# Starting products before the norm's statistics: per-group input load, and TensorE's square sums moved behind the first product of each norm

A Trainium2 kernel in raw Bass, reviewed for correctness before it was run.

## The reference

~~~python
import math
import jax, jax.numpy as jnp
from jax import lax
import numpy as np
D_MODEL = 1024
BATCH = 1
SEQ = 1024
DEPTH = 2
DEC_BATCH = 8
DEC_SEQ = 4
PAST_LEN = 1024
PAGE_SIZE = 128
N_A = max(1, DEPTH // 2)
N_B = DEPTH - N_A
A_KDIM = 128
A_HEADS = D_MODEL // A_KDIM
A_VDIM = D_MODEL // A_HEADS
A_HK = A_HEADS * A_KDIM
A_HV = A_HEADS * A_VDIM
HGRN_CHUNK = 64
SB_HEAD_DIM = 64
SB_HEADS = D_MODEL // SB_HEAD_DIM
SB_HD = SB_HEADS * SB_HEAD_DIM
SB_BLOCK = 128
SB_BIAS_INIT = -6.0
D_FF = ((8 * D_MODEL // 3 + 255) // 256) * 256
PLE_DIM = 256
EPS = 1e-6
kernel_name = "yoco_hgrn2_stickbreaking_step"
def rmsnorm(x, g):
    xf = x.astype(jnp.float32)
    y = xf * lax.rsqrt(jnp.mean(xf * xf, axis=-1, keepdims=True) + EPS)
    return y.astype(x.dtype) * g
def swiglu(xn, w_in, w_out):
    gu = xn @ w_in
    gate, up = gu[..., :D_FF], gu[..., D_FF:]
    return (jax.nn.silu(gate) * up) @ w_out
def ple_add(h, p, g, w_pe, w_pg):
    gate = jax.nn.sigmoid(rmsnorm(h, g) @ w_pg)
    return (p @ w_pe) * gate
def hgrn2_chunk_step(S, xs):
    q, k, lf, v = xs
    C = q.shape[1]
    G = jnp.cumsum(lf, axis=1)
    causal = jnp.tril(jnp.ones((C, C), dtype=bool))[None, :, :, None, None]
    diff = G[:, :, None] - G[:, None, :]
    dec = jnp.exp(jnp.where(causal, diff, -jnp.inf))
    att = jnp.einsum('bthk,bshk,btshk->bhts', q, k, dec)
    intra = jnp.einsum('bhts,bshv->bthv', att, v)
    inter = jnp.einsum('bthk,bhkv->bthv', q * jnp.exp(G), S)
    g_last = G[:, -1]
    k_dec = k * jnp.exp(g_last[:, None] - G)
    S_new = jnp.exp(g_last)[..., None] * S + jnp.einsum('bshk,bshv->bhkv', k_dec, v)
    return S_new, intra + inter
def hgrn2_mix(xn, S0, w_in, lb, g_onorm, w_o):
    B, L, _ = xn.shape
    proj = xn @ w_in
    q = proj[..., :A_HK]
    f = proj[..., A_HK:2 * A_HK]
    i = proj[..., 2 * A_HK:2 * A_HK + A_HV]
    og = proj[..., 2 * A_HK + A_HV:]
    q = jax.nn.silu(q.astype(jnp.float32)).reshape(B, L, A_HEADS, A_KDIM)
    fg = lb + (1.0 - lb) * jax.nn.sigmoid(f.astype(jnp.float32))
    lf = jnp.log(fg).reshape(B, L, A_HEADS, A_KDIM)
    kk = (1.0 - fg).reshape(B, L, A_HEADS, A_KDIM)
    v = i.astype(jnp.float32).reshape(B, L, A_HEADS, A_VDIM)
    C = HGRN_CHUNK if L % HGRN_CHUNK == 0 else L
    n = L // C
    def to_chunks(a):
        return a.reshape(B, n, C, A_HEADS, a.shape[-1]).transpose(1, 0, 2, 3, 4)
    S_fin, o = lax.scan(hgrn2_chunk_step, S0.astype(jnp.float32),
                        (to_chunks(q), to_chunks(kk), to_chunks(lf), to_chunks(v)))
    o = o.transpose(1, 0, 2, 3, 4).reshape(B, L, A_HEADS, A_VDIM)
    o = o * lax.rsqrt(jnp.mean(o * o, axis=-1, keepdims=True) + EPS)
    o = o * g_onorm.reshape(A_HEADS, A_VDIM).astype(jnp.float32)
    o = o.reshape(B, L, A_HV) * jax.nn.silu(og.astype(jnp.float32))
    return o.astype(xn.dtype) @ w_o, S_fin
def sb_block(q, k, v, bias, q_pos, k_pos):
    z = jnp.einsum('bqhd,bkhd->bhqk', q.astype(jnp.float32), k.astype(jnp.float32)) / math.sqrt(SB_HEAD_DIM)
    z = z + bias.astype(jnp.float32)[None, :, None, None]
    mask = (k_pos[None, :] < q_pos[:, None])[None, None]
    log_1mb = jnp.where(mask, jax.nn.log_sigmoid(-z), 0.0)
    tail = lax.cumsum(log_1mb, axis=3, reverse=True) - log_1mb
    log_a = jnp.where(mask, jax.nn.log_sigmoid(z) + tail, -jnp.inf)
    a = jnp.exp(log_a)
    o = jnp.einsum('bhqk,bkhd->bqhd', a, v.astype(jnp.float32))
    return o.astype(q.dtype)
def sb_attention(q, k, v, bias, q_pos, k_pos):
    B, Tq = q.shape[0], q.shape[1]
    if Tq % SB_BLOCK == 0 and Tq > SB_BLOCK:
        nb = Tq // SB_BLOCK
        qb = q.reshape(B, nb, SB_BLOCK, SB_HEADS, SB_HEAD_DIM).transpose(1, 0, 2, 3, 4)
        pb = q_pos.reshape(nb, SB_BLOCK)
        ob = lax.map(lambda a: sb_block(a[0], k, v, bias, a[1], k_pos), (qb, pb))
        return ob.transpose(1, 0, 2, 3, 4).reshape(B, Tq, SB_HEADS, SB_HEAD_DIM)
    return sb_block(q, k, v, bias, q_pos, k_pos)
def trunk(x, p, state_a, past_k, past_v, lbs, w_a_in, g_a_onorm, w_a_o, g_kv, w_kv, w_b_q, w_b_o, sb_bias,
          g_mix, g_ffn, w_ffn_in, w_ffn_out, g_ple, w_ple_in, w_ple_gate, g_final):
    B, L, _ = x.shape
    past_len = 0 if past_k is None else past_k.shape[1]
    q_pos = past_len + jnp.arange(L, dtype=jnp.int32)
    k_pos = jnp.arange(past_len + L, dtype=jnp.int32)
    h = x
    new_states = []
    k_new = v_new = k_all = v_all = None
    for layer in range(DEPTH):
        hn = rmsnorm(h, g_mix[layer])
        if layer < N_A:
            mix, s = hgrn2_mix(hn, state_a[layer], w_a_in[layer], lbs[layer], g_a_onorm[layer], w_a_o[layer])
            new_states.append(s)
        else:
            j = layer - N_A
            q = (hn @ w_b_q[j]).reshape(B, L, SB_HEADS, SB_HEAD_DIM)
            mix = sb_attention(q, k_all, v_all, sb_bias[j], q_pos, k_pos).reshape(B, L, SB_HD) @ w_b_o[j]
        h = h + mix
        h = h + swiglu(rmsnorm(h, g_ffn[layer]), w_ffn_in[layer], w_ffn_out[layer])
        h = h + ple_add(h, p[layer], g_ple[layer], w_ple_in[layer], w_ple_gate[layer])
        if layer == N_A - 1:
            kv = rmsnorm(h, g_kv) @ w_kv
            k_new = kv[..., :SB_HD].reshape(B, L, SB_HEADS, SB_HEAD_DIM)
            v_new = kv[..., SB_HD:].reshape(B, L, SB_HEADS, SB_HEAD_DIM)
            if past_k is None:
                k_all, v_all = k_new, v_new
            else:
                k_all = jnp.concatenate([past_k.astype(k_new.dtype), k_new], axis=1)
                v_all = jnp.concatenate([past_v.astype(v_new.dtype), v_new], axis=1)
    y = rmsnorm(h, g_final)
    return y, jnp.stack(new_states, axis=0), k_new, v_new
def setup_inputs(seed: int = 0) -> dict:
    key = jax.random.key(seed)
    ks = jax.random.split(key, 32)
    n_pages = PAST_LEN // PAGE_SIZE
    n_used = DEC_BATCH * n_pages
    n_pool = n_used + n_used // 4
    f32 = jnp.float32
    def nrm(k, shape, scale=1.0):
        return jax.random.normal(k, shape, f32) * scale
    def gain(k, shape):
        return 1.0 + 0.02 * jax.random.normal(k, shape, f32)
    perm = jax.random.permutation(ks[0], n_pool).astype(jnp.int32)
    page_table = perm[:n_used].reshape(DEC_BATCH, n_pages)
    return {
        "x_prompt": nrm(ks[1], (BATCH, SEQ, D_MODEL)),
        "x_sample": nrm(ks[2], (DEC_BATCH, DEC_SEQ, D_MODEL)),
        "p_prompt": nrm(ks[3], (DEPTH, BATCH, SEQ, PLE_DIM)),
        "p_sample": nrm(ks[4], (DEPTH, DEC_BATCH, DEC_SEQ, PLE_DIM)),
        "state_hgrn": nrm(ks[5], (N_A, DEC_BATCH, A_HEADS, A_KDIM, A_VDIM), 0.3),
        "cache_k": nrm(ks[6], (n_pool, PAGE_SIZE, SB_HEADS, SB_HEAD_DIM)),
        "cache_v": nrm(ks[7], (n_pool, PAGE_SIZE, SB_HEADS, SB_HEAD_DIM)),
        "page_table": page_table,
        "a_lb": nrm(ks[8], (N_A + 1, A_HK), 0.1),
        "w_a_in": nrm(ks[9], (N_A, D_MODEL, 2 * A_HK + 2 * A_HV), D_MODEL ** -0.5),
        "g_a_onorm": gain(ks[10], (N_A, A_HV)),
        "w_a_o": nrm(ks[11], (N_A, A_HV, D_MODEL), A_HV ** -0.5),
        "g_kv": gain(ks[12], (D_MODEL,)),
        "w_kv": nrm(ks[13], (D_MODEL, 2 * SB_HD), D_MODEL ** -0.5),
        "w_b_q": nrm(ks[14], (N_B, D_MODEL, SB_HD), D_MODEL ** -0.5),
        "w_b_o": nrm(ks[15], (N_B, SB_HD, D_MODEL), SB_HD ** -0.5),
        "sb_bias": SB_BIAS_INIT + nrm(ks[24], (N_B, SB_HEADS), 0.1),
        "g_mix": gain(ks[16], (DEPTH, D_MODEL)),
        "g_ffn": gain(ks[17], (DEPTH, D_MODEL)),
        "w_ffn_in": nrm(ks[18], (DEPTH, D_MODEL, 2 * D_FF), D_MODEL ** -0.5),
        "w_ffn_out": nrm(ks[19], (DEPTH, D_FF, D_MODEL), D_FF ** -0.5),
        "g_ple": gain(ks[20], (DEPTH, D_MODEL)),
        "w_ple_in": nrm(ks[21], (DEPTH, PLE_DIM, D_MODEL), PLE_DIM ** -0.5),
        "w_ple_gate": nrm(ks[22], (DEPTH, D_MODEL, D_MODEL), D_MODEL ** -0.5),
        "g_final": gain(ks[23], (D_MODEL,)),
    }
def reference(x_prompt, x_sample, p_prompt, p_sample, state_hgrn, cache_k, cache_v, page_table,
              a_lb, w_a_in, g_a_onorm, w_a_o, g_kv, w_kv, w_b_q, w_b_o, sb_bias, g_mix, g_ffn,
              w_ffn_in, w_ffn_out, g_ple, w_ple_in, w_ple_gate, g_final):
    lbs = jnp.cumsum(jax.nn.softmax(a_lb.astype(jnp.float32), axis=0), axis=0)[:N_A]
    s0_prompt = jnp.zeros((N_A, x_prompt.shape[0], A_HEADS, A_KDIM, A_VDIM), jnp.float32)
    y_prompt, st_prompt, k_prompt, v_prompt = trunk(
        x_prompt, p_prompt, s0_prompt, None, None, lbs, w_a_in, g_a_onorm, w_a_o, g_kv, w_kv,
        w_b_q, w_b_o, sb_bias, g_mix, g_ffn, w_ffn_in, w_ffn_out, g_ple, w_ple_in, w_ple_gate, g_final)
    db, n_pages = page_table.shape
    past_k = cache_k[page_table].reshape(db, n_pages * PAGE_SIZE, SB_HEADS, SB_HEAD_DIM)
    past_v = cache_v[page_table].reshape(db, n_pages * PAGE_SIZE, SB_HEADS, SB_HEAD_DIM)
    y_sample, st_sample, k_sample, v_sample = trunk(
        x_sample, p_sample, state_hgrn, past_k, past_v, lbs, w_a_in, g_a_onorm, w_a_o, g_kv, w_kv,
        w_b_q, w_b_o, sb_bias, g_mix, g_ffn, w_ffn_in, w_ffn_out, g_ple, w_ple_in, w_ple_gate, g_final)
    return (y_prompt, y_sample, st_prompt, st_sample, k_prompt, v_prompt, k_sample, v_sample)
_drawn_inputs = setup_inputs
def setup_inputs(seed=0):
    import zlib
    import numpy as np
    out = dict(_drawn_inputs(seed))
    spreads = {}
    factors = {'g_a_onorm': 5.338,
     'g_kv': 8.235,
     'sb_bias': 64.0,
     'g_mix': 2.714,
     'g_ffn': 3.393,
     'g_ple': 64.0,
     'g_final': 8.468,
     'w_b_q': 8.0,
     'w_b_o': 8.0}
    for name, (base, spread) in spreads.items():
        noise = np.random.default_rng([zlib.crc32(name.encode()), seed]).standard_normal(out[name].shape)
        drawn = base * np.exp(spread * noise) if base else spread * noise
        out[name] = __import__('jax').numpy.asarray(drawn.astype(out[name].dtype))
    for name, factor in factors.items():
        out[name] = (out[name] * factor).astype(out[name].dtype)
    return out
~~~

## The kernel before

This version passed the check below.

Parts that the change does not touch are left out, as marked.

~~~python
from contextlib import ExitStack, contextmanager
import numpy as np
import concourse.bass as bass
from concourse import mybir
F32 = mybir.dt.float32
F32R = mybir.dt.float32r
BF16 = mybir.dt.bfloat16
I32 = mybir.dt.int32
ALU = mybir.AluOpType
ACT = mybir.ActivationFunctionType
AX_X = mybir.AxisListType.X
P = 128
D = 1024
KT = D // P
TP = 1024
NB, QS = 8, 4
TS = NB * QS
T = TP + TS
G = 3
GW = T // G
FF = 2816
FT = FF // P
PLE = 256
PK = PLE // P
HEADS_A = 8
HEADS_B = 16
PAIRS = HEADS_B // 2
HD = 64
NPG = 8
POOLPG = 80
EPS = 1e-6
SLAB = 8 * P
TILES_A = TP // P
LN_FLOOR = 7.6e-10
HALVES = (64, 32, 16, 8, 4)
NL = len(HALVES)
XQ, XK, XQD, XKD = NL, NL + 1, NL + 2, NL + 3
NX = NL + 4
PARTS = ((0, 3), (3, NL + 2), (NL + 2, NX))
GRP = 256
BIG = 1e30
KRING = 4
VRING = 4
N_A = HEADS_A * 6
N_F = FT * 3
N_P = KT * 2
N_KV = 16
N_Q = 8
N_O = 8
BEFORE = N_A + N_F + N_P + N_KV + N_Q
NSLAB = BEFORE + N_O + N_F + N_P
STEPS = 20
PAGE_STEPS = {0: (0, 1), 1: (2, 3), 3: (4, 5), 4: (6, 7)}
SX_STEP = 5
SL_STEP = 9
SA_STEP = 10
SOWN = 5
# ... lines 58 to 66 left out
@contextmanager
def looped(i, reps, **counts):
    for c, k in counts.values():
        c.off = i * k
    start = {n: c.n for n, (c, k) in counts.items()}
    yield
    for n, (c, k) in counts.items():
        assert c.n - start[n] == k, (n, c.n - start[n], k)
        c.n = start[n] + k * reps
        c.off = 0
def turns(eng, reps, peel, **counts):
    for t in range(peel):
        yield t
    with eng.Fori(peel, reps) as i, looped(i - peel, reps - peel, **counts):
        yield i
def wait(eng, sem, value):
# ... lines 83 to 85 left out
def yoco_step(nc, wstream, xT, pT, state, kT_cache, v_cache, table, lbT, gains, g_on, sb_bias,
              yT, st_prompt, st_sample, kT_out, vT_out):
    with ExitStack() as ctx:
        def sb(name, shape, dt=F32):
            return ctx.enter_context(nc.sbuf_tensor(name, shape, dt))
        def sem(name):
            return ctx.enter_context(nc.semaphore(name))
        h_scratch = nc.dram_tensor("h_scratch", [P, KT, T], F32, kind="Internal").ap()
        qT_scratch = nc.dram_tensor("qT_scratch", [D, T], F32, kind="Internal").ap()
        psum = ctx.enter_context(nc.psum_tensor("psum", [P, 8, 512], F32))
# ... lines 96 to 107 left out
        gain = sb("gain", [P, 8, KT])
        gon = sb("gon", [P, HEADS_A])
        lbr = sb("lbr", [P, 2, KT])
        lb = sb("lb", [P, KT])
        omlb = sb("omlb", [P, KT])
        biasB = sb("biasB", [P, HEADS_B])
        c_eps = sb("c_eps", [P, 1])
        c_one = sb("c_one", [P, 1])
        c_epsv = sb("c_epsv", [P, 1])
        WORK = 12900
        work = sb("work", [P, WORK])
        class Carve:
            def __init__(self, place=None, size=WORK):
                self.at, self.place, self.size = 0, work if place is None else place, size
            def take(self, *shape):
                n = int(np.prod(shape))
                v = self.place[:, self.at:self.at + n]
                self.at += n
                assert self.at <= self.size, (self.at, self.size)
                if len(shape) == 2:
                    return v.rearrange("p (a b) -> p a b", a=shape[0])
                if len(shape) == 3:
                    return v.rearrange("p (a b c) -> p a b c", a=shape[0], b=shape[1])
                return v
        s_const = sem("s_const")
        s_cload = sem("s_cload")
        s_xload = sem("s_xload")
        landed = [sem("landed0"), sem("landed1")]
        split_go = sem("split_go")
        split_hi = sem("split_hi")
        w_ready = sem("w_ready")
        w_used = sem("w_used")
        unit_done = sem("unit_done")
        unit_free = sem("unit_free")
        xh_done = sem("xh_done")
        x_ready = sem("x_ready")
        sq_done = sem("sq_done")
        ssq_done = sem("ssq_done")
        nsum_done = sem("nsum_done")
        rstd_done = sem("rstd_done")
        dself = sem("dself")
        aself = sem("aself")
        act_in = sem("act_in")
        fg_done = sem("fg_done")
        g_done = sem("g_done")
        d_done = sem("d_done")
        e_done = sem("e_done")
        xg_ready = sem("xg_ready")
        pe_lev = sem("pe_lev")
        lev_free = sem("lev_free")
        att_done = sem("att_done")
        pe_kt = sem("pe_kt")
        kd_tok = sem("kd_tok")
# ... lines 161 to 223 left out
        X = w.take(NX, GRP)
# ... lines 225 to 231 left out
        S = w.take(P)
# ... lines 233 to 269 left out
                         for i in range(3)]
        kn = sb("kn", [P, PAIRS, TS])
        k_hi = [wh[:, e, :] for e in range(2)]
        k_lo = [wl[:, e, :] for e in range(2)]
        q_hl = [ah[:, e, 0:TP] for e in range(2)]
        def kq_raw(e, which):
            return raw[:, which, :] if e == 0 else kq1[:, which, :]
        tbl = sb("tbl", [1, NB * NPG], I32)
        U_A = HEADS_A * 36
        U_F0 = U_A + FT * 30
        U_P0 = U_F0 + KT * 6
        U_KV = U_P0 + 16 * G
        U_Q = U_KV + KT * G
        U_O = U_Q + KT * G
        U_F1 = U_O + FT * 30
        U_P1 = U_F1 + KT * 6
        G_MIX0, G_FFN0, G_PLE0, G_KV, G_MIX1, G_FFN1, G_PLE1, G_FIN = range(8)
        def cols(g):
            return slice(g * GW, (g + 1) * GW)
        def flat(ap):
            return ap.bitcast(F32)
        def vslot(s):
            return vpg[:, s, :] if s < VRING - 1 else vlast
        block = ctx.enter_context(nc.Block())
        @block.sync
        def _(sp):
            sp.dma_start(h[:, :, :], xT.rearrange("(k p) t -> p k t", p=P)).then_inc(s_xload, 16)
            n = Count()
            def load_slab(slot):
                i = n.up()
                wait(sp, w_ready, i - 2)
                src = wstream[bass.ds(i - 1, 1), :, :].rearrange("o p c -> (o p) c")
                sp.dma_start(raw[:, slot, :], src).then_inc(landed[slot], 16)
            load_slab(0)
            load_slab(1)
            with sp.Fori(0, BEFORE // 2 - 1) as i, looped(i, BEFORE // 2 - 1, n=(n, 2)):
                load_slab(0)
                load_slab(1)
            sp.wait_ge(rstd_done, 4 * G)
            sp.wait_ge(x_ready, 4 * G * KT)
            sp.wait_ge(xh_done, 4 * G * KT)
            sp.dma_start(h_scratch, h[:, :, :]).then_inc(h_away, 16)
            sp.dma_start(tbl[0:1, :], table).then_inc(tb_in, 16)
            sp.wait_ge(stg_out[0], 16 * 12)
            sp.wait_ge(stg_out[1], 16 * 12)
            for dst, src in ((qs_, qT_scratch), (kn[:, :, :], kT_out), (vnT, vT_out)):
                sp.dma_start(dst, src.rearrange("(j p) t -> p j t", p=P)[:, :, TP:T]).then_inc(q_in, 16)
            sp.wait_ge(h_away, 16)
            sp.wait_ge(tb_in, 16)
            def page(kind, m, p):
                ring, free, came, dst, src = ((KRING, kpg_free, pg_k, kpg, kT_cache) if kind == "k" else
                                              (VRING, vpg_free, pg_v, vpg, v_cache))
                phys = sp.value_load(tbl[0:1, bass.ds(m, 1)], min_val=0, max_val=POOLPG - 1)
# ... lines 323 to 337 left out
            for m in range(KRING):
                page("k", m, m)
            for j in turns(sp, PAIRS - 1, 1):
                load_v(j)
                for m in range(KRING, NPG):
# ... lines 343 to 361 left out
            rest = (NSLAB - BEFORE) // 2 - 1
            with sp.Fori(0, rest) as i, looped(i, rest, n=(n, 2)):
                load_slab(0)
                load_slab(1)
# ... lines 366 to 369 left out
        def _(pool):
# ... lines 371 to 416 left out
            pairs = BEFORE // 2 - 1
            with pool.Fori(0, pairs) as i, looped(i, pairs, n=(n, 2)):
                split(0)
                split(1)
# ... lines 421 to 435 left out
            did(nc.gpsimd.memset(suf[:, NPG - 1, :], 0.0))
            did(nc.gpsimd.memset(qblk[:, :, :, :], 0.0))
            pool.sem_inc(maskd, 1)
            pool.wait_ge(pe_z, 16 * PAIRS)
            rest = (NSLAB - BEFORE) // 2
            with pool.Fori(0, rest) as i, looped(i, rest, n=(n, 2)):
                split(0)
                split(1)
        @block.scalar
        def _(act):
            own, sqs, nsums = Count(), Count(), Count()
            units = Count()
            def did(ins):
                ins.then_inc(aself, 1)
                act.wait_ge(aself, own.up())
            act.dma_start(gain[:, :, :], gains).then_inc(s_cload, 16)
            act.dma_start(gon[:, :], g_on).then_inc(s_cload, 16)
            act.dma_start(lbr[:, :, :], lbT).then_inc(s_cload, 16)
            act.dma_start(biasB[:, :], sb_bias.broadcast_to([P, HEADS_B])).then_inc(s_cload, 16)
            act.wait_ge(s_cload, 64)
            act.wait_ge(s_const, 5)
            act.wait_ge(dself, 1)
            did(nc.scalar.activation(omlb[:, :], lb[:, :], ACT.Sigmoid, scale=-1.0))
            did(nc.scalar.activation(lb[:, :], lb[:, :], ACT.Sigmoid))
            def norm(gi):
                for g in range(G):
                    for k in range(KT if gi is not None else 0):
                        nc.scalar.activation(xh[:, k, cols(g)], h[:, k, cols(g)], ACT.Copy,
                                             scale=gain[:, gi, k:k + 1]).then_inc(xh_done, 1)
                    i = sqs.up()
                    wait(act, ssq_done, i - 1)
                    nc.scalar.activation(sq, h[:, :, cols(g)], ACT.Square).then_inc(sq_done, 1)
                for g in range(G):
                    act.wait_ge(nsum_done, nsums.up())
                    did(nc.scalar.activation(rstd[:, cols(g)], bank[4 + g][:, 0:GW], ACT.Ln,
                                             bias=c_eps[:, 0:1], scale=1.0 / D))
                    nc.scalar.activation(rstd[:, cols(g)], rstd[:, cols(g)], ACT.Exp, scale=-0.5)\
                        .then_inc(rstd_done, 1)
            act.wait_ge(s_xload, 16)
            norm(G_MIX0)
            forget, decays, exponents, kts, outs, osums, vts, states, heads, vtoks, ons = [Count() for _ in range(11)]
            def group_exps(width, levels):
                for lo, hi in PARTS if levels else PARTS[1:]:
                    act.wait_ge(d_done, exponents.up())
                    lo = lo if levels else max(lo, XQ)
                    nc.scalar.activation(X[:, lo:hi, 0:width], X[:, lo:hi, 0:width], ACT.Exp).then_inc(e_done, 1)
            def tile_copies(rows, at, fresh):
                i = kts.up()
                act.wait_ge(pe_kt, i)
                wait(act, pe_u, i - 1)
                nc.scalar.activation(kdt[0:rows, :], bank[5][0:rows, 0:P], ACT.Copy).then_inc(kd_tok, 1)
                act.wait_ge(pe_o, outs.up())
                if fresh:
                    wait(act, on_done, ons.up() - 1)
                nc.scalar.activation(o_s[:, at:at + rows], bank[7][:, at:at + rows], ACT.Copy).then_inc(o_copied, 1)
            def output_rms(width):
                act.wait_ge(pe_osum, osums.up())
                did(nc.scalar.activation(orst[:, 0:width], bank[7][:, GRP:GRP + width], ACT.Ln,
                                         bias=c_eps[:, 0:1], scale=1.0 / P))
                nc.scalar.activation(orst[:, 0:width], orst[:, 0:width], ACT.Exp, scale=-0.5).then_inc(orstd_done, 1)
            def v_copies():
                for c in range(TILES_A + 1):
                    rows = P if c < TILES_A else TS
                    act.wait_ge(pe_vt, vts.up())
                    nc.scalar.activation(vtok[0:rows, c, :], bank[5 + c % 2][0:rows, 0:P], ACT.Copy)\
# ... lines 501 to 504 left out
            def mix(head):
# ... lines 506 to 516 left out
                for g in range(TP // GRP):
                    tile_copies(P, 0, True)
                    tile_copies(P, P, False)
                    if g < TP // GRP - 1:
                        group_exps(GRP, True)
                    else:
                        group_exps(TS, False)
                    output_rms(GRP)
                tile_copies(TS, 0, True)
# ... lines 526 to 532 left out
            rounds = HEADS_A - 1
            for i in turns(
                    act, rounds, 1, own=(own, 5), fo=(forget, 1), de=(decays, 1), ex=(exponents, 14), kt=(kts, 9),
                    ou=(outs, 9), os=(osums, 5), vt=(vts, 9), st=(states, TILES_A + 2), he=(heads, 1), on=(ons, 5),
                    un=(units, 36)):
                mix(i)
                gate_act_og()
# ... lines 540 to 544 left out
            def gate_groups(func):
                for g in range(G):
                    act.wait_ge(unit_free, units.up())
                    nc.scalar.activation(gate_s[:, cols(g)], gate_s[:, cols(g)], func).then_inc(gate_act, 1)
            def ffn(gi):
                act.wait_ge(unit_free, units.at())
                norm(gi)
                with act.Fori(0, FT // 2) as i, looped(i, FT // 2, un=(units, 60), pr=(prods, 6)):
                    for buf in range(2):
                        gate_groups(ACT.Silu)
                        for g in range(G):
                            act.wait_ge(a_prod, prods.up())
                            nc.scalar.activation(ah[:, buf, cols(g)], up_s[:, cols(g)], ACT.Copy).then_inc(a_hi, 1)
                        units.up(G)
                    units.up(2 * KT * G)
            def ple(gi, layer):
                act.wait_ge(unit_free, units.at())
                act.dma_start(praw, pT[bass.ds(layer, 1), :, :, :].rearrange("o p k t -> (o p) k t")).then_inc(p_in, 16)
                norm(gi)
                act.wait_ge(p_in, 16 * ples.up())
                nc.scalar.activation(ah[:, :, :], praw, ACT.Copy).then_inc(a_hi, 1)
                with act.Fori(0, KT) as i, looped(i, KT, un=(units, 6)):
                    gate_groups(ACT.Sigmoid)
                    units.up(G)
            def staged(dst):
                dst_t = dst.rearrange("(n p) t -> n p t", p=P)
                with act.Fori(0, KT // 2) as i, looped(i, KT // 2, un=(units, 2 * G)):
                    for s in range(2):
                        act.wait_ge(unit_free, units.up(G))
# ... lines 574 to 577 left out
            act.wait_ge(unit_free, units.at())
            norm(G_KV)
            staged(kT_out)
            staged(vT_out)
            act.wait_ge(unit_free, units.at())
            norm(G_MIX1)
            staged(qT_scratch)
            assert units.n == U_Q
# ... lines 586 to 592 left out
            for j in turns(act, PAIRS, 1, own=(own, 16), mi=(mins, 16), la=(las, 16), av=(avs, 16), se=(seqs, 1),
# ... lines 594 to 604 left out
                for it in range(STEPS):
                    if it < 16:
                        L = P * (it // 2 + 1)
# ... lines 608 to 628 left out
                    if 2 <= it < 18:
                        n = it - 2
                        L = min(P * (n // 2 + 1), 512)
# ... lines 632 to 646 left out
            assert units.n == U_P1
            norm(None)
            act.wait_ge(s_out, HEADS_A * 32)
            act.wait_ge(stg_out[0], 16 * 12)
            act.wait_ge(stg_out[1], 16 * 12)
        @block.vector
        def _(dve):
# ... lines 654 to 660 left out
            def evac(dst):
                for g in range(G):
                    dve.wait_ge(unit_done, units.up())
                    nc.vector.tensor_tensor(dst[:, cols(g)], bank[g][:, 0:GW], rstd[:, cols(g)], ALU.mult)\
                        .then_inc(unit_free, 1)
            def add_to_h(n):
                for g in range(G):
                    dve.wait_ge(unit_done, units.up())
                    nc.vector.tensor_tensor(h[:, n, cols(g)], h[:, n, cols(g)], bank[g][:, 0:GW], ALU.add)\
                        .then_inc(unit_free, 1)
            def norm(gi):
                wait(dve, unit_free, units.at())
                for g in range(G):
                    for k in range(KT if gi is not None else 0):
                        dve.wait_ge(xh_done, xhs.up())
                        nc.vector.scalar_tensor_tensor(xl[:, k, cols(g)], h[:, k, cols(g)], gain[:, gi, k:k + 1],
                                                       flat(xh[:, k, cols(g)]), ALU.mult, ALU.subtract)\
                            .then_inc(x_ready, 1)
                    dve.wait_ge(sq_done, sqs.up())
                    nc.vector.tensor_reduce(ssq[:, g, :], sq.rearrange("p k t -> p t k"), AX_X, ALU.add)\
                        .then_inc(ssq_done, 1)
                dve.wait_ge(rstd_done, rst.up(G))
            norm(G_MIX0)
            ins_, exps, levs, us, os_, oc, orst_, heads, vts, gs, souts, fgs, ons = [Count() for _ in range(13)]
            def by_group(ap, at, width, *shape):
# ... lines 686 to 759 left out
            def mix(head, ahead):
# ... lines 761 to 778 left out
                for g in range(TP // GRP):
                    after = ((g + 1) * GRP, GRP, True) if g < TP // GRP - 1 else (TP, TS, False)
                    scores(2 * g)
                    levatt.up()
# ... lines 783 to 821 left out
            rounds = HEADS_A - 1
            for i in turns(
                    dve, rounds, 1, own=(own, 18), un=(units, 36), ins=(ins_, 4), ex=(exps, 15), le=(levs, 17), us=(us, 9),
                    os=(os_, 9), oc=(oc, 9), ors=(orst_, 5), he=(heads, 1), vt=(vts, 9), gs=(gs, 10), fg=(fgs, 1),
                    on=(ons, 5), la=(levatt, 9)):
                mix(i, True)
            mix(rounds, False)
            assert units.n == U_A
            gates, his = Count(), Count()
            def ffn(gi):
                norm(gi)
                with dve.Fori(0, FT // 2) as i, looped(i, FT // 2, un=(units, 60), ga=(gates, 6), hi=(his, 6)):
                    for buf in range(2):
                        evac(gate_s)
                        evac(up_s)
                        dve.wait_ge(unit_free, units.at())
                        for g in range(G):
                            dve.wait_ge(gate_act, gates.up())
                            nc.vector.tensor_tensor(up_s[:, cols(g)], up_s[:, cols(g)], gate_s[:, cols(g)], ALU.mult)\
                                .then_inc(a_prod, 1)
                        for g in range(G):
                            dve.wait_ge(a_hi, his.up())
                            nc.vector.tensor_tensor(al[:, buf, cols(g)], up_s[:, cols(g)], flat(ah[:, buf, cols(g)]),
                                                    ALU.subtract).then_inc(a_ready, 1)
                    for buf in range(2):
                        for n in range(KT):
                            add_to_h(n)
            def ple(gi):
                norm(gi)
                dve.wait_ge(a_hi, his.up())
                nc.vector.tensor_tensor(al[:, :, :], praw, flat(ah[:, :, :]), ALU.subtract).then_inc(a_ready, 1)
                with dve.Fori(0, KT) as n, looped(n, KT, un=(units, 6), ga=(gates, 3), own=(own, 3)):
                    evac(gate_s)
                    for g in range(G):
                        dve.wait_ge(gate_act, gates.up())
                        dve.wait_ge(unit_done, units.up())
                        did(nc.vector.tensor_tensor(gate_s[:, cols(g)], gate_s[:, cols(g)], bank[g][:, 0:GW], ALU.mult))
                        hv = h[:, bass.ds(n, 1), cols(g)].rearrange("p o t -> p (o t)")
                        nc.vector.tensor_tensor(hv, hv, gate_s[:, cols(g)], ALU.add).then_inc(unit_free, 1)
            tiles = Count()
            def stage_tiles(scale):
                for i in turns(dve, KT // 2, 1, un=(units, 2 * G), ti=(tiles, 2)):
                    for s in range(2):
                        t = tiles.up()
                        for g in range(G):
                            dve.wait_ge(unit_done, units.up())
                            if g == 0:
                                wait(dve, stg_out[s], ((tiles.n - 1) // 2) * 16 + tiles.off * 8)
                            nc.vector.scalar_tensor_tensor(stage[:, s, cols(g)], bank[g][:, 0:GW], scale,
                                                           rstd[:, cols(g)], ALU.mult, ALU.mult).then_inc(unit_free, 1)
            ffn(G_FFN0)
            ple(G_PLE0)
            norm(G_KV)
            stage_tiles(1.0)
            stage_tiles(1.0)
            norm(G_MIX1)
            stage_tiles(HD ** -0.5)
            assert units.n == U_Q
# ... lines 880 to 892 left out
            def scores_of(n):
                L = P * (n // 2 + 1)
                return psum[:, 2 * (n % 2):2 * (n % 2) + 2, :].rearrange("p a b -> p (a b)")[:, 0:L]
            for j in turns(dve, PAIRS, 1, own=(own, 32 + SOWN), zs=(zs, 16), sp=(sps, 16), se=(seqs, 1),
# ... lines 897 to 903 left out
                for it in range(STEPS):
# ... lines 905 to 928 left out
                    if 1 <= it < 17:
                        n = it - 1
                        L = P * (n // 2 + 1)
# ... lines 932 to 939 left out
                    if 2 <= it < 18:
                        n = it - 2
                        i = ats.up()
                        if n >= 8:
                            L = P * (n // 2 + 1)
# ... lines 945 to 985 left out
            ple(G_PLE1)
            norm(None)
            for k in range(KT):
                nc.vector.scalar_tensor_tensor(h[:, k, :], h[:, k, :], gain[:, G_FIN, k:k + 1], rstd[:, :],
                                               ALU.mult, ALU.mult).then_inc(y_done, 1)
        @block.tensor
        def _(pe):
            slabs, units, xs, norms = Count(), Count(), Count(), Count()
            mm = nc.tensor.matmul
            def slab():
                pe.wait_ge(w_ready, slabs.up())
                fresh[0] = True
                return (slabs.n - 1) % 2
            fresh = [False]
            def unit_start():
                wait(pe, unit_free, units.up() - G)
            def exact(out, slot, tile, mh, ml, first, last):
                ws = slice(tile * P, (tile + 1) * P)
                ins = mm(out, wh[:, slot, ws], mh, start=first, stop=False)
                if fresh[0]:
                    ins.then_inc(w_used, 1)
                    fresh[0] = False
                mm(out, wh[:, slot, ws], ml, start=False, stop=False)
                return mm(out, wl[:, slot, ws], mh, start=False, stop=last)
            def product_x(n_tiles_k=KT):
                slot = slab()
                for g in range(G):
                    unit_start()
                    for k in range(KT):
                        last = exact(bank[g][:, 0:GW], slot, k, xh[:, k, cols(g)], xl[:, k, cols(g)], k == 0, k == KT - 1)
                    last.then_inc(unit_done, 1)
            def product_a(slot, tile, buf, first=True, last=True):
                for g in range(G):
                    unit_start()
                    exact(bank[g][:, 0:GW], slot, tile, ah[:, buf, cols(g)], al[:, buf, cols(g)], True, True)\
                        .then_inc(unit_done, 1)
            def norm(x=True):
                for g in range(G):
                    pe.wait_ge(ssq_done, norms.up())
                    mm(bank[4 + g][:, 0:GW], ones[:, :], ssq[:, g, :], start=True, stop=True).then_inc(nsum_done, 1)
                if x:
                    pe.wait_ge(x_ready, xs.up(G * KT))
            pe.wait_ge(s_const, 5)
            norm()
            groups, levs, kts, us, outs, heads, sds, ons, vts, atts, osqs, vtk = [Count() for _ in range(12)]
            osum = Count()
            def level_scores(c):
                ts = slice(c % 2 * P, c % 2 * P + P)
                for half, bk in ((0, 3), (1, 4)):
                    wait(pe, lev_free, levs.up() - 2)
                    for l in range(3 * half, 3 * half + 3):
                        lhs, rhs = (X[:, l, ts], X[:, l, ts]) if l < NL else (X[:, XK, ts], X[:, XQ, ts])
                        last = mm(bank[bk][:, (l % 3) * P:(l % 3 + 1) * P], lhs, rhs, start=True, stop=True)
                    last.then_inc(pe_lev, 1)
            def keys_transposed(c, rows):
                at = c % 2 * P
                i = kts.up()
                wait(pe, kd_tok, i - 1)
                nc.tensor.transpose(bank[5][0:rows, 0:P], X[:, XKD, at:at + rows], ident[:, :]).then_inc(pe_kt, 1)
            def tile_output(c):
                at = c % 2 * P
                pe.wait_ge(kd_tok, us.up())
                pe.wait_ge(s_done, sds.up())
                mm(bank[6][:, 0:P], kdt[:, :], vtok[:, c, :], start=True, stop=True).then_inc(pe_u, 1)
                pe.wait_ge(att_done, atts.up())
                wait(pe, o_copied, outs.up() - 1)
                wait(pe, orstd_done, osqs.at())
                o = bank[7][:, at:at + P]
                mm(o, S, X[:, XQD, at:at + P], start=True, stop=False)
                mm(o, vtok[:, c, :], att[:, :], start=False, stop=True).then_inc(pe_o, 1)
            def output_sums(width):
                pe.wait_ge(osq_done, osqs.up())
# ... lines 1058 to 1067 left out
            def mix(ahead):
# ... lines 1069 to 1094 left out
                o = bank[7]
                mm(o[:, 0:TS], vtok[0:TS, TILES_A, :], att[0:TS, 0:TS], start=True, stop=False)
                for b in range(NB):
                    last = mm(o[:, QS * b:QS * b + QS], S0[:, b, :], X[:, XQD, QS * b:QS * b + QS], start=False,
                              stop=(b == NB - 1))
                last.then_inc(pe_o, 1)
                mm(bank[3][:, :], kdt[0:TS, :], vb[:, 0:4, :], start=True, stop=True)
                mm(bank[4][:, :], kdt[0:TS, :], vb[:, 4:8, :], start=True, stop=True).then_inc(pe_u, 1)
                output_sums(TS)
                if ahead:
                    product_x()
                    product_x()
                    v_transposed()
                pe.wait_ge(on_done, ons.up(5))
                for half in range(2):
                    slot = slab()
                    for n in range(4):
                        product_a(slot, n, 0)
            for _ in range(4):
                product_x()
            v_transposed()
            rounds = HEADS_A - 1
            for i in turns(
                    pe, rounds, 1, sl=(slabs, 6), un=(units, 36), gr=(groups, 5), le=(levs, 17), kt=(kts, 9), us=(us, 9),
                    ou=(outs, 9), he=(heads, 1), sd=(sds, 10), on=(ons, 5), vt=(vts, 9), at=(atts, 9), os=(osqs, 5),
                    vk=(vtk, 9)):
                mix(True)
            mix(False)
            ars = Count()
            def ffn():
                norm()
                with pe.Fori(0, FT // 2) as i, looped(i, FT // 2, sl=(slabs, 6), un=(units, 60), ar=(ars, 6)):
                    for _ in range(4):
                        product_x()
                    for buf in range(2):
                        slot = slab()
                        pe.wait_ge(a_ready, ars.up(3))
                        for n in range(KT):
                            product_a(slot, n, buf)
            def ple():
                norm()
                pe.wait_ge(a_ready, ars.up())
                with pe.Fori(0, KT) as i, looped(i, KT, sl=(slabs, 2), un=(units, 6)):
                    product_x()
                    slot = slab()
                    for g in range(G):
                        unit_start()
                        for k in range(PK):
                            last = exact(bank[g][:, 0:GW], slot, k, ah[:, k, cols(g)], al[:, k, cols(g)], k == 0,
                                         k == PK - 1)
                        last.then_inc(unit_done, 1)
            def products(n):
                with pe.Fori(0, n // 2) as i, looped(i, n // 2, sl=(slabs, 2), un=(units, 6)):
                    product_x()
                    product_x()
            ffn()
            ple()
            norm()
            products(16)
            norm()
            products(KT)
            assert units.n == U_Q and slabs.n == BEFORE
            pairs, zs, ats, avs, vpgs = [Count() for _ in range(5)]
            tr = nc.tensor.transpose
            pe.wait_ge(unit_free, units.at())
            pe.wait_ge(q_in, 48)
            for j in range(PAIRS):
                last = tr(bank[4 + j // 4][0:TS, j % 4 * P:(j % 4 + 1) * P], vnT[:, j, :], ident[:, :])
                if j % 4 == 3:
                    last.then_inc(pe_vn, 1)
            pe.wait_ge(vn_done, 2)
            pe.wait_ge(qblk_done, 1)
            pe.wait_ge(maskd, 1)
            for b in turns(pe, PAIRS, 1, pa=(pairs, 1), zs=(zs, 16), at=(ats, 16), av=(avs, 16), vp=(vpgs, 8)):
                seq = pairs.up()
                def sample_scores(pages):
                    for pg in pages:
                        pe.wait_ge(pg_k[pg % KRING], (pg // KRING + 1) * 16 + b * (NPG // KRING * 16))
                        for jj in range(PAIRS):
# ... lines 1174 to 1181 left out
                for it in range(STEPS):
                    if it < 16:
# ... lines 1184 to 1191 left out
                        def score(out, keys, last):
                            mm(out, qq, k_hi[hh][:, keys], start=True, stop=False)
                            mm(out, qq, k_lo[hh][:, keys], start=False, stop=last)
                        for half in range(-(-before // 512)):
                            n = min(512, before - 512 * half)
                            score(bank[2 * hh + half][:, 0:n], slice(512 * half, 512 * half + n), True)
                        out = bank[2 * hh + before // 512][:, before % 512:before % 512 + P]
                        score(out, slice(before, before + P), False)
                        mm(out, ident_b[:, :], negm[:, :], start=False, stop=True).then_inc(pe_z, 1)
                    if 2 <= it < 18:
                        n = it - 2
# ... lines 1203 to 1234 left out
                    if it == SL_STEP - 1:
                        pe.wait_ge(suf_step, (b + 1) * NPG)
                        tail = bank[7].rearrange("p (g c) -> p g c", g=NPG)
                        mm(tail, triP, ssp[:, 0:NPG, :], start=True, stop=False)
                        mm(tail, ones[:, :], suf, start=False, stop=False)
                        mm(tail, ones[0:TS, :], ssp[0:TS, NPG:NPG + 1, :].broadcast_to([TS, NPG, 64]),
                           start=False, stop=True)
                        mm(bank[3][0:TS, 0:64], triP[0:TS, 0:TS], ssp[0:TS, NPG, :], start=True, stop=True)\
                            .then_inc(stail, 1)
                    if SA_STEP < it <= SA_STEP + NPG:
                        pg = it - SA_STEP - 1
                        if pg == 0:
                            pe.wait_ge(sexp, seq)
                            mm(bank[7][:, 0:64], zer, szl[:, 0, :], start=True, stop=False)
                        pe.wait_ge(pg_v[pg % VRING], (pg // VRING + 1) * 16 + b * (NPG // VRING * 16))
                        for jj in range(PAIRS):
                            last = mm(bank[7][:, jj * 8:jj * 8 + 8], vslot(pg % VRING)[:, jj * P:(jj + 1) * P],
                                      szl[:, pg, jj * 8:jj * 8 + 8], start=False, stop=False)
                        last.then_inc(vpg_free, 1)
                        vpgs.up()
                        if pg == NPG - 1:
                            for jj in range(PAIRS):
                                last = mm(bank[7][:, jj * 8:jj * 8 + 8], vn[0:TS, jj * P:(jj + 1) * P],
                                          szl[0:TS, NPG, jj * 8:jj * 8 + 8], start=False, stop=(jj == PAIRS - 1))
                            last.then_inc(sav, 1)
            pe.wait_ge(o_lo, 16 * PAIRS)
            pe.wait_ge(so_done, NB)
            products(N_O)
            ffn()
            ple()
            norm(False)
def kernel(x_prompt, x_sample, p_prompt, p_sample, state_hgrn, cache_k, cache_v, page_table, a_lb, w_a_in,
           g_a_onorm, w_a_o, g_kv, w_kv, w_b_q, w_b_o, sb_bias, g_mix, g_ffn, w_ffn_in, w_ffn_out, g_ple,
           w_ple_in, w_ple_gate, g_final):
    import numpy as _np
    import concourse.bacc as _bacc
    from concourse import mybir as _mybir
    from concourse.bass_utils import run_bass_kernel_spmd as _run
    f32 = _np.float32
    A = lambda a: _np.asarray(a)
    def tall(wt, col):
        return A(wt)[:, col * P:(col + 1) * P].reshape(-1, P, P).transpose(1, 0, 2)
    def wide(wt, row, c0, c1):
        return A(wt)[row * P:(row + 1) * P, c0:c1].reshape(P, -1, P)
    stream = _np.zeros((NSLAB, P, 8, P), f32)
    at = [0]
    def put(s):
        stream[at[0], :, :s.shape[1], :] = s
        at[0] += 1
    wa, wo = A(w_a_in)[0], A(w_a_o)[0]
    def ffn(l):
        wi, wu = A(w_ffn_in)[l], A(w_ffn_out)[l]
        for c in range(0, FT, 2):
            for t in (c, c + 1):
                put(tall(wi, t))
                put(tall(wi, FT + t))
            for t in (c, c + 1):
                put(wide(wu, t, 0, D))
# ... lines 1293 to 1315 left out
    def tokens_T(prompt, sample):
        return _np.concatenate([A(prompt).reshape(TP, -1), A(sample).reshape(TS, -1)]).T
    xT = _np.ascontiguousarray(tokens_T(x_prompt, x_sample))
    pT = _np.stack([tokens_T(A(p_prompt)[l], A(p_sample)[l]).reshape(PK, P, T).transpose(1, 0, 2) for l in range(2)])
    cols_ = lambda v: A(v).reshape(KT, P).T
    gm, gf, gp = A(g_mix), A(g_ffn), A(g_ple)
    gains = _np.stack([cols_(v) for v in (gm[0], gf[0], gp[0], g_kv, gm[1], gf[1], gp[1], g_final)], axis=1)
    ins = {
        "wstream": stream.reshape(NSLAB, P, SLAB),
        "xT": xT,
        "pT": pT,
        "state": A(state_hgrn)[0].transpose(1, 2, 0, 3),
# ... lines 1328 to 1337 left out
    }
    nc = _bacc.Bacc("TRN2", target_bir_lowering=False, num_devices=1)
    arrays, args = {}, {}
    for name, a in ins.items():
        a = _np.ascontiguousarray(a)
        arrays[f"in_{name}"] = a
        args[name] = nc.dram_tensor(f"in_{name}", a.shape, _mybir.dt.from_np(a.dtype), kind="ExternalInput").ap()
    for name, shape in outs.items():
        args[name] = nc.dram_tensor(f"out_{name}", shape, _mybir.dt.float32, kind="ExternalOutput").ap()
# ... lines 1347 to 1358 left out
~~~

## The change

The change shortens the idle time of TensorE at each RMSNorm. The input `h` is loaded in three column groups with a semaphore each, so the first norm can begin on group 0 while the rest is still arriving. On TensorE, `norm()` now only marks that `xh`/`xl` have been renewed. The next `product_x` waits for `x_ready` group by group and issues the square-sum matmuls after its own, since `rstd` is needed only when the product is evacuated. The product loops peel their first trip through `turns` so that these extra instructions stand outside the hardware loop.

~~~diff
--- before.py
+++ after.py
@@ -130,9 +130,9 @@
                     return v.rearrange("p (a b c) -> p a b c", a=shape[0], b=shape[1])
                 return v
         s_const = sem("s_const")
         s_cload = sem("s_cload")
-        s_xload = sem("s_xload")
+        s_xload = [sem(f"s_xload{g}") for g in range(G)]
         landed = [sem("landed0"), sem("landed1")]
         split_go = sem("split_go")
         split_hi = sem("split_hi")
         w_ready = sem("w_ready")
@@ -292,9 +292,11 @@
             return vpg[:, s, :] if s < VRING - 1 else vlast
         block = ctx.enter_context(nc.Block())
         @block.sync
         def _(sp):
-            sp.dma_start(h[:, :, :], xT.rearrange("(k p) t -> p k t", p=P)).then_inc(s_xload, 16)
+            for g in range(G):
+                sp.dma_start(h[:, :, cols(g)], xT.rearrange("(k p) t -> p k t", p=P)[:, :, cols(g)])\
+                    .then_inc(s_xload[g], 16)
             n = Count()
             def load_slab(slot):
                 i = n.up()
                 wait(sp, w_ready, i - 2)
@@ -458,8 +460,10 @@
             did(nc.scalar.activation(omlb[:, :], lb[:, :], ACT.Sigmoid, scale=-1.0))
             did(nc.scalar.activation(lb[:, :], lb[:, :], ACT.Sigmoid))
             def norm(gi):
                 for g in range(G):
+                    if gi == G_MIX0:
+                        act.wait_ge(s_xload[g], 16)
                     for k in range(KT if gi is not None else 0):
                         nc.scalar.activation(xh[:, k, cols(g)], h[:, k, cols(g)], ACT.Copy,
                                              scale=gain[:, gi, k:k + 1]).then_inc(xh_done, 1)
                     i = sqs.up()
@@ -470,9 +474,8 @@
                     did(nc.scalar.activation(rstd[:, cols(g)], bank[4 + g][:, 0:GW], ACT.Ln,
                                              bias=c_eps[:, 0:1], scale=1.0 / D))
                     nc.scalar.activation(rstd[:, cols(g)], rstd[:, cols(g)], ACT.Exp, scale=-0.5)\
                         .then_inc(rstd_done, 1)
-            act.wait_ge(s_xload, 16)
             norm(G_MIX0)
             forget, decays, exponents, kts, outs, osums, vts, states, heads, vtoks, ons = [Count() for _ in range(11)]
             def group_exps(width, levels):
                 for lo, hi in PARTS if levels else PARTS[1:]:
@@ -1010,22 +1013,28 @@
             def product_x(n_tiles_k=KT):
                 slot = slab()
                 for g in range(G):
                     unit_start()
+                    if renewed[0]:
+                        pe.wait_ge(x_ready, xs.up(KT))
                     for k in range(KT):
                         last = exact(bank[g][:, 0:GW], slot, k, xh[:, k, cols(g)], xl[:, k, cols(g)], k == 0, k == KT - 1)
                     last.then_inc(unit_done, 1)
+                if renewed[0]:
+                    renewed[0] = False
+                    square_sums()
             def product_a(slot, tile, buf, first=True, last=True):
                 for g in range(G):
                     unit_start()
                     exact(bank[g][:, 0:GW], slot, tile, ah[:, buf, cols(g)], al[:, buf, cols(g)], True, True)\
                         .then_inc(unit_done, 1)
-            def norm(x=True):
+            renewed = [False]
+            def square_sums():
                 for g in range(G):
                     pe.wait_ge(ssq_done, norms.up())
                     mm(bank[4 + g][:, 0:GW], ones[:, :], ssq[:, g, :], start=True, stop=True).then_inc(nsum_done, 1)
-                if x:
-                    pe.wait_ge(x_ready, xs.up(G * KT))
+            def norm():
+                renewed[0] = True
             pe.wait_ge(s_const, 5)
             norm()
             groups, levs, kts, us, outs, heads, sds, ons, vts, atts, osqs, vtk = [Count() for _ in range(12)]
             osum = Count()
@@ -1122,9 +1131,9 @@
             mix(False)
             ars = Count()
             def ffn():
                 norm()
-                with pe.Fori(0, FT // 2) as i, looped(i, FT // 2, sl=(slabs, 6), un=(units, 60), ar=(ars, 6)):
+                for i in turns(pe, FT // 2, 1, sl=(slabs, 6), un=(units, 60), ar=(ars, 6)):
                     for _ in range(4):
                         product_x()
                     for buf in range(2):
                         slot = slab()
@@ -1133,9 +1142,9 @@
                             product_a(slot, n, buf)
             def ple():
                 norm()
                 pe.wait_ge(a_ready, ars.up())
-                with pe.Fori(0, KT) as i, looped(i, KT, sl=(slabs, 2), un=(units, 6)):
+                for i in turns(pe, KT, 1, sl=(slabs, 2), un=(units, 6)):
                     product_x()
                     slot = slab()
                     for g in range(G):
                         unit_start()
@@ -1143,9 +1152,9 @@
                             last = exact(bank[g][:, 0:GW], slot, k, ah[:, k, cols(g)], al[:, k, cols(g)], k == 0,
                                          k == PK - 1)
                         last.then_inc(unit_done, 1)
             def products(n):
-                with pe.Fori(0, n // 2) as i, looped(i, n // 2, sl=(slabs, 2), un=(units, 6)):
+                for i in turns(pe, n // 2, 1, sl=(slabs, 2), un=(units, 6)):
                     product_x()
                     product_x()
             ffn()
             ple()
@@ -1261,9 +1270,9 @@
             pe.wait_ge(so_done, NB)
             products(N_O)
             ffn()
             ple()
-            norm(False)
+            square_sums()
 def kernel(x_prompt, x_sample, p_prompt, p_sample, state_hgrn, cache_k, cache_v, page_table, a_lb, w_a_in,
            g_a_onorm, w_a_o, g_kv, w_kv, w_b_q, w_b_o, sb_bias, g_mix, g_ffn, w_ffn_in, w_ffn_out, g_ple,
            w_ple_in, w_ple_gate, g_final):
     import numpy as _np
~~~

## The check

The check is the build for the chip, then a run in the instruction-level simulator with its race detector on. The run must end, and the outputs must be finite and agree with the reference within bounds. The ways it can end:

A. it passes
B. a data race: two accesses to the same memory (SBUF, PSUM or DRAM) that nothing orders, a PSUM bank conflict among them
C. a semaphore race: a wait that different increments can meet, or an increment or clear that is not ordered with a wait and can change what the wait sees
D. deadlock or hang: instructions wait on each other for ever, whether the build finds the cycle, the simulator stops, or the run times out
E. NaN or inf turns up in an output or on the way
F. wrong values: finite, but they differ from the reference by more than the check allows
G. a read of memory that was never written or still holds another tile's data, or an access out of bounds
H. the build refuses the kernel: no space, an operand or instruction that the hardware rules do not allow, or a check of the builder such as low-precision accumulation
I. the chip stops the program with an error

## The review, before the run

**Input load.** Each `s_xload[g]` gets 16 from one DMA, and ACT waits `s_xload[g], 16` before it reads `h[:, :, cols(g)]`. DVE reads the same columns only after `xh_done` or `sq_done`, so it is ordered through ACT. The three DMAs write disjoint columns and share no semaphore. Safe.

**xh/xl into TensorE.** DVE raises `x_ready` in order, g outer and k inner. `xs.up(KT)` per group therefore asks for 8, 16, 24, and then continues from 24 at the next norm. ACT's write of `xh` is covered through `xh_done`. Rewriting is held by `act.wait_ge(unit_free, units.at())` and DVE's `wait(dve, unit_free, units.at())`. Safe.

**PSUM.** Products use banks 0 to 2 and square sums use banks 4 to 6. `square_sums` still waits `ssq_done`, which follows every earlier reader of those banks on ACT and DVE. Safe.

**Peeling.** `renewed` is a Python flag, cleared while the peeled trip is traced, so no looped body contains the waits. `xs` and `norms` move only in the peeled trip. `slabs`, `units` and `ars` keep their per-trip counts. `products(N_O)` runs with the flag clear. The final `square_sums()` equals the old `norm(False)`. Safe.

**Does anything TensorE waits for, before its first `product_x`, itself need the square sums?** The square sums used to be issued inside `norm()`; now they come only after a whole `product_x`.

- First mix: `norm()`, then four `product_x`. The first one needs only `w_ready`, `unit_free` and `x_ready`. No cycle.
- `ffn`: `product_x` comes first, and `a_ready` is awaited only after four products. No cycle.
- `products(16)` and `products(KT)`: `product_x` comes first. No cycle.
- `ple`: this one has a wait in between.

TensorE in `ple`:

`norm()` → `pe.wait_ge(a_ready, ars.up())` → `product_x()` → `square_sums()`

`ffn` consumes 11 trips × 6 = 66 of `a_ready`, and DVE gives exactly 66 there. So `ple` waits for 67.

The 67th increment is on DVE's `tensor_tensor(al[:, :, :], praw, ...)`, which stands after DVE's `norm(gi)`. That norm ends in `dve.wait_ge(rstd_done, rst.up(G))`. For the third norm this asks for 9, and `rstd_done` stands at 6.

ACT raises `rstd_done` only after `act.wait_ge(nsum_done, nsums.up())`, asking for 7 while two norms have given 6. The 7th `nsum_done` comes from `square_sums`, behind the `a_ready` wait on TensorE.

The cycle closes: TensorE waits for `a_ready` 67 from DVE, DVE waits for `rstd_done` from ACT, and ACT waits for `nsum_done` from TensorE. A second path closes it too: ACT's copy of `praw` into `ah`, which raises `a_hi`, also stands after ACT's `norm(gi)`.

No other increment can break it. `ssq_done` and `x_ready` do reach 9 and 72, but TensorE never arrives at either wait. Each engine runs its stream in order, so nothing overtakes the blocked wait. In the old code `norm()` issued the square sums before the `a_ready` wait, and that kept this order legal.

The hang comes in layer 0's `ple`, after the mix and the first `ffn` have run. Nothing before that point looks racy or malformed. Numerics are unchanged, because the same matmuls run on the same operands.

**Least trusted place:** `pe.wait_ge(a_ready, ars.up())` in TensorE's `ple`, between `norm()` and the first `product_x()`. Moving that wait behind the first `product_x`, before the `ah`/`al` matmuls, would break the cycle.

Chances: A 2%, B 2%, C 1%, D 93%, E 0.5%, F 0.5%, G 0.5%, H 0.5%, I 0%.

Forecast: D

## The result

The version deadlocked.

~~~text
DeadlockException: Deadlock detected!
simulate(): machine quiescent with 17 timeline(s) still parked — deadlock:
  core 0 I-1094: parked on SemWait { wait: SyncWait { sync_type: semaphore, id: 110, ant_name: Some("w_used"), wait_mode: sem_ge_reg, wait_value: None, wait_reg: Some("Pool_tmp_1088") }, receive_overhead_ns: 8 }
  core 0 I-13420: parked on SemWait { wait: SyncWait { sync_type: semaphore, id: 109, ant_name: Some("w_ready"), wait_mode: sem_ge_reg, wait_value: None, wait_reg: Some("SP_tmp_67") }, receive_overhead_ns: 0 }
  core 0 I-13685: parked on DeviceAcquire { device: Engine { engine: Activation, component: WAIT_STAGE }, role: OTHER, parts: DeviceParts { mask: 65535, mode: 0 } }
  core 0 I-13686: parked on DeviceAcquire { device: Engine { engine: Activation, component: WAIT_STAGE }, role: OTHER, parts: DeviceParts { mask: 65535, mode: 0 } }
  core 0 I-13687: parked on DeviceAcquire { device: Engine { engine: Activation, component: WAIT_STAGE }, role: OTHER, parts: DeviceParts { mask: 65535, mode: 0 } }
  core 0 I-13688: parked on DeviceAcquire { device: Engine { engine: Activation, component: WAIT_STAGE }, role: OTHER, parts: DeviceParts { mask: 65535, mode: 0 } }
  core 0 I-13689: parked on DeviceAcquire { device: Engine { engine: Activation, component: WAIT_STAGE }, role: OTHER, parts: DeviceParts { mask: 65535, mode: 0 } }
  core 0 I-1876: parked on SemWait { wait: SyncWait { sync_type: semaphore, id: 117, ant_name: Some("nsum_done"), wait_mode: sem_ge_imm, wait_value: Some(7), wait_reg: None }, receive_overhead_ns: 8 }
  core 0 I-1878: parked on DeviceAcquire { device: Engine { engine: Activation, component: WAIT_STAGE }, role: OTHER, parts: DeviceParts { mask: 65535, mode: 0 } }
  core 0 I-1880: parked on DeviceAcquire { device: Engine { engine: Activation, component: WAIT_STAGE }, role: OTHER, parts: DeviceParts { mask: 65535, mode: 0 } }
  core 0 I-1882: parked on DeviceAcquire { device: Engine { engine: Activation, component: WAIT_STAGE }, role: OTHER, parts: DeviceParts { mask: 65535, mode: 0 } }
  core 0 I-4683: parked on SemWait { wait: SyncWait { sync_type: semaphore, id: 118, ant_name: Some("rstd_done"), wait_mode: sem_ge_imm, wait_value: Some(9), wait_reg: None }, receive_overhead_ns: 11 }
  core 0 I-9599: parked on SemWait { wait: SyncWait { sync_type: semaphore, id: 147, ant_
~~~

## The repair

A later version passed the same check. Against the failing version:

~~~diff
--- before.py
+++ after.py
@@ -1136,21 +1136,23 @@
                     for _ in range(4):
                         product_x()
                     for buf in range(2):
                         slot = slab()
                         pe.wait_ge(a_ready, ars.up(3))
                         for n in range(KT):
                             product_a(slot, n, buf)
             def ple():
                 norm()
-                pe.wait_ge(a_ready, ars.up())
+                parts = ars.up()
                 for i in turns(pe, KT, 1, sl=(slabs, 2), un=(units, 6)):
                     product_x()
+                    if isinstance(i, int):
+                        pe.wait_ge(a_ready, parts)
                     slot = slab()
                     for g in range(G):
                         unit_start()
                         for k in range(PK):
                             last = exact(bank[g][:, 0:GW], slot, k, ah[:, k, cols(g)], al[:, k, cols(g)], k == 0,
                                          k == PK - 1)
                         last.then_inc(unit_done, 1)
             def products(n):
                 for i in turns(pe, n // 2, 1, sl=(slabs, 2), un=(units, 6)):
~~~

## Why

**The fault.** The change moved the square-sum matmuls out of TensorE's `norm()`, which now only does `renewed[0] = True`. They are issued by `square_sums()` at the end of the next `product_x`. In `ple` an older line stands between the two:

`norm()` → `pe.wait_ge(a_ready, ars.up())` → `product_x()` → `square_sums()`

That was legal while `norm()` itself raised `nsum_done` before the wait. After the change it is not.

**Code order on the three engines in `ple`.**

- TensorE: wait for `a_ready`, then the product, then the matmuls that raise `nsum_done`.
- VectorE: `norm(gi)`, which ends in `dve.wait_ge(rstd_done, rst.up(G))`. Only then come the wait for `a_hi` and the subtraction into `al` that raises `a_ready`.
- ScalarE: `norm(gi)`, which waits for `nsum_done` before it raises `rstd_done`. Only then comes the copy of `praw` into `ah` that raises `a_hi`.

**The counts.** The first `ffn` runs FT // 2 = 11 trips and takes 6 of `a_ready` in each, 66 in all, and VectorE gives 66. TensorE's wait in the first `ple` therefore asks for 67. Two norms of three groups have left `nsum_done` and `rstd_done` at 6. This is the third norm, so ScalarE asks for `nsum_done` 7, and VectorE asks for `rstd_done` 9.

The message shows exactly these: `nsum_done` with `wait_value: Some(7)` and `rstd_done` with `wait_value: Some(9)`. TensorE holds `nsum_done` 7 behind its wait for `a_ready`, VectorE holds `a_ready` 67 behind its wait for `rstd_done`, and ScalarE holds `rstd_done` behind its wait for `nsum_done`.

VectorE stands at the end of its norm, so it has already issued that norm's `ssq_done` and `x_ready` work. Neither of those is what TensorE lacks.

The parked waits on `w_used` and `w_ready` follow from this. TensorE takes no more slabs, so the Pool split and the weight loads stop behind it. The entries on the Activation `WAIT_STAGE` are instructions queued behind the blocked wait.

**The repair.** `parts = ars.up()` takes the same count at the same place but does not wait. The `pe.wait_ge(a_ready, parts)` now stands after `product_x()`, under `if isinstance(i, int)`, which is true only in the peeled trip. TensorE therefore runs the first gate product, which reads `xh`, `xl` and a weight slab but neither `ah` nor `al`, and then the square sums. ScalarE and VectorE can finish the norm, and `a_ready` follows.

This cures the fault and does not merely silence the check. The wait still precedes the first `exact` that reads `ah` and `al`. One wait is enough, because later trips reread the same `ah` and `al`. Every changed line of the repair belongs to this; `ffn` and `products` appear only as context.

**Not settled.** The message is cut off inside the entry for semaphore id 147, so the parked wait on `a_ready` is not printed by name. It is inferred from the code. The second `ple` has the same order and would have met the same cycle, but the run never reached it.

## On a chip

It would hang on a chip too: the three waits are real semaphore waits in the code, each engine runs its own stream, and no increment can satisfy them. The Trainium skill's page Debugging Trainium Hangs names an unsatisfiable set of semaphore waits as a cause of kernel hangs, with the run ending in a timeout; not run on a chip.

## The review in hindsight

The forecast was right, and for the right reason. The deciding step was the question "Does anything TensorE waits for, before its first `product_x`, itself need the square sums?", put to each caller of `norm()` in turn. The first mix, `ffn` and `products` were cleared because `product_x` comes first there, and `ple` stood out because of the wait in between.

The numbers were worked out before the run: `nsum_done` 7 and `rstd_done` 9 are the two values that the message prints. The place named as least trusted, and the move suggested for it, are what the repair changes. No real flaw shows in the part that bears on the result.

## What to carry to other kernels

When a producer's work is moved later in an engine's stream, list every wait that now stands before it, at each place that calls it. Follow each wait to the engine that satisfies it, and check whether this engine needs the delayed work, either itself or through the waits of another engine. A helper with several callers can be safe in all but one, as `norm()` was here. Moving the blocking wait down to just before the first read of the data it guards can break such a cycle and keeps that read ordered; check also that none of the instructions it is moved past relied on the wait.
